# A change to a kernel

A Trainium2 kernel in raw Bass. Each change is traced through the code before it is run; then its result is given, and at the end why.

## The inputs

From the reference program:

~~~python
D_MODEL = 1024
BATCH = 1
SEQ = 256
DEPTH = 2
GRID_W = 64
CTX_LEN = 256
FNET_GROUPS = 4
FNET_GROUP_DIM = 128
FNET_WIDTH = FNET_GROUPS * FNET_GROUP_DIM
NA_HEADS = 8
NA_HEAD_DIM = 64
NA_WIDTH = NA_HEADS * NA_HEAD_DIM
NA_KH = 8
NA_KW = 16
NA_SCALE = NA_HEAD_DIM ** -0.5
MLA_HEADS = 8
MLA_Q_LORA = 256
MLA_KV_LORA = 128
MLA_NOPE_DIM = 64
MLA_ROPE_DIM = 32
MLA_V_DIM = 64
MLA_WIDTH = MLA_HEADS * MLA_V_DIM
MLA_SCALE = (MLA_NOPE_DIM + MLA_ROPE_DIM) ** -0.5
ATTN_BLOCK = 128
ROPE_BASE = 10000.0
N_BRANCH = 3
BRANCH_DIM = 512
FFN_HIDDEN = -(-8 * D_MODEL // (3 * 256)) * 256
NORM_EPS = 1e-5
DEEPNORM_ALPHA = (2 * DEPTH) ** 0.25
DEEPNORM_BETA = (8 * DEPTH) ** -0.25
IN_SIZES = (FNET_WIDTH, NA_WIDTH, NA_WIDTH, NA_WIDTH, MLA_Q_LORA, MLA_KV_LORA, MLA_ROPE_DIM, N_BRANCH * D_MODEL)
IN_DIM = int(sum(IN_SIZES))
IN_OFFSETS = [int(v) for v in np.cumsum(IN_SIZES)[:-1]]
N_MIXERS = 2
N_LAYERS_A = (DEPTH + N_MIXERS - 1) // N_MIXERS
LRU_WIDTH = D_MODEL
def setup_inputs(seed=0):
    out = dict(first_inputs(seed))
    for name, value in second_inputs(seed + 1).items():
        if name != "x":
            out[name + "_2"] = value
    return out
def setup_inputs(seed=0):
    import zlib
    import numpy as np
    out = dict(_drawn_inputs(seed))
    spreads = {}
    factors = {'c_ctx': 3.597,
     'b_mod': 3.173,
     'mla_q_norm_g': 8.0,
     'mla_kv_norm_g': 8.0,
     'w_qr': 4.685,
     'na_rpb': 8.0,
     'norm_mix_g_2': 3.459,
     'lru_b_y_2': 8.0,
     'lru_b_in_2': 6.433,
     'lru_conv_b_2': 5.9,
     'lru_b_a_2': 8.0,
     'lru_b_x_2': 8.0,
     'lru_b_out_2': 22.759,
     'norm_ffn_g_2': 3.703,
     'pool_scale_2': 4.201}
    for name, (base, spread) in spreads.items():
        noise = np.random.default_rng([zlib.crc32(name.encode()), seed]).standard_normal(out[name].shape)
        drawn = base * np.exp(spread * noise) if base else spread * noise
        out[name] = jnp.asarray(drawn.astype(out[name].dtype))
    for name, factor in factors.items():
        out[name] = (out[name] * factor).astype(out[name].dtype)
    return out
~~~

## The kernel

This version passes the check below. Parts that the changes do not touch are left out, as marked.

~~~python
from contextlib import ExitStack
import numpy as np
import concourse.bass as bass
from concourse import mybir
F32 = mybir.dt.float32
F32R = mybir.dt.float32r
ALU = mybir.AluOpType
ACT = mybir.ActivationFunctionType
AX = mybir.AxisListType
P = 128
D = 1024
KT = D // P
SEQ = 256
CTX = 256
TOK = SEQ + CTX
GRID_W = 64
HEADS = 8
# ... lines 18 to 25 left out
RPB_RUN = 5 * 31 + GRID_W
# ... lines 27 to 29 left out
C_POOL = C_DFT + 256 + 512 + 512
C_ALL = C_POOL + 4 * SEQ
# ... lines 32 to 48 left out
    inv = 10000.0 ** (-np.arange(8, dtype=np.float64) / 8)
    ang = np.concatenate([(pos // GRID_W)[:, None] * inv, (pos % GRID_W)[:, None] * inv], 1)
    for half in range(2):
# ... lines 52 to 71 left out
    for half in range(2):
        rows = slice(half * P, half * P + P)
        at = C_DFT + 256 + half * SEQ
# ... lines 75 to 79 left out
class Quiet:
    def done(self, *a, **k):
        return self
    activation = tensor_tensor = tensor_scalar = scalar_tensor_tensor = tensor_copy = tensor_reduce = done
    reciprocal = memset = matmul = transpose = dma_start = wait_ge = then_inc = mul = copy = done
    tensor_tensor_scan = done
class Counts:
    def __init__(self, eng, sems, own, dry=False):
# ... lines 88 to 100 left out
    def at(self, name, further=0):
        return self.value(name, self.start[name] + further)
    def own(self, name):
        return self.value(name, self.count[name])
    def up(self, name, by=1):
        assert name in self.names, name
        self.count[name] += by
        return self.sems[name]
OWN = {
# ... lines 110 to 120 stand in the diff
    offset = [16512]
    def sb(name, shape, dt=F32, at=None):
        size = 4
        for s in shape[1:]:
            size *= s
# ... lines 126 to 130 left out
    X = sb("X", [P, KT, TOK])
    AH_AT = offset[0]
    AH = sb("AH", [P, KT, TOK], F32R)
# ... lines 134 to 140 left out
    YH = sb("YH", [P, 4, TOK], F32R)
    YL = sb("YL", [P, 4, TOK], F32R)
    MACC = sb("MACC", [P, KT, TOK])
    VEC = sb("VEC", [P, 4, P])
# ... lines 145 to 149 left out
    DER = sb("DER", [P, 12, KT])
    SM = sb("SM", [P, 16])
    REG = offset[0]
    def reg(name, at, shape, dt=F32):
        return sb(name, shape, dt, at=REG + 4 * at)
# ... lines 155 to 178 left out
    S1 = reg("S1", 10240, [P, TOK])
# ... lines 180 to 188 left out
                              for j, at in enumerate((AH_AT, AL_AT, YH_AT)))
    VROWS = reg("VROWS", 8192, [P, 4, P])
    GB = reg("GB", 0, [P, KT, SEQ])
    XR = reg("XR", 2048, [P, KT, 260])
    XC = reg("XC", 4128, [P, KT, SEQ])
# ... lines 194 to 203 stand in the diff
    PS = [stack.enter_context(nc.psum_tensor(f"ps{b}", [P, 512], F32)) for b in range(8)]
    sem = {n: stack.enter_context(nc.semaphore(n)) for names in OWN.values() for n in names}
    Y8H, Y8L = (y[:, :, :].rearrange("p a b -> p (a b)").rearrange("p (k n) -> p k n", k=KT) for y in (YH, YL))
    IDENT = CON[:, C_ID:C_ID + P]
    COS = CON[64:96, C_COS:C_COS + SEQ]
# ... lines 209 to 229 left out
    class Side:
        def __init__(self, mat, chunk, per_turn=0):
            self.mat, self.chunk, self.per_turn = mat, chunk, per_turn
        def at(self, K):
            return self.chunk if not self.per_turn or K.turn is None else K.turn * self.per_turn + self.chunk
        def sp(self, e, K, j):
            if K.s("side_rows") + j:
                e.wait_ge(sem["side_rows"], K.at("side_rows", j))
            if K.s("qkv_done"):
                e.wait_ge(sem["qkv_done"], K.at("qkv_done"))
            src = rows(wmod[self.mat])
            c = self.at(K)
            s = src[:, :, c * 512:(c + 1) * 512] if K.turn is None or not self.per_turn else src[:, :, bass.ds(c * 512, 512)]
            e.dma_start(SIDE[:, :, :], s).then_inc(K.up("side_loaded", 16), 16)
# ... lines 244 to 246 left out
                e.wait_ge(sem["side_added"], K.at("side_added", j))
# ... lines 248 to 254 left out
        def act(self, e, K, j):
            e.wait_ge(sem["side_rows"], K.at("side_rows", j + 1))
            e.activation(MODROW[:, :], PS[4][:, :], ACT.Copy).then_inc(K.up("side_row_copied"), 1)
# ... lines 258 to 276 left out
    class Unit:
# ... lines 278 to 282 left out
        tokens = (0, TOK)
        nxt = None
        loaded = False
        ready = None
# ... lines 287 to 305 left out
        def sp(self, e, K):
            if not self.loaded:
                self.load(e, K)
            if self.side:
                self.side.sp(e, K, 0)
# ... lines 311 to 313 left out
                    e.wait_ge(sem["weight_low"], K.at("weight_low", 2 * p - 6))
# ... lines 315 to 320 left out
        def split_dve(self, e, K, m):
# ... lines 322 to 324 left out
            e.tensor_tensor(SL[:, m, 0:kt, :], RAW[p][:, 0:kt, o:o + P], SH[:, m, 0:kt, :].bitcast(F32),
                            ALU.subtract).then_inc(K.up("weight_low"), 1)
        def order(self):
            first = 4 if self.by_k else 2 if self.late else 0
# ... lines 329 to 335 left out
        def pe(self, e, K):
            waited = -1
            if self.side and self.by_k:
                self.side.pe_rows(e, K, 0)
            for m, k in self.order():
                if self.side and (m, k) == (1, 0) and not self.by_k:
                    self.side.pe_rows(e, K, 0)
                if self.side and (m, k) == (3, 0) and not self.by_k:
                    self.side.pe_turn(e, K, 0)
                c0, c1 = self.wide(m)
                ps = PS[m][:, 0:c1 - c0]
                xh, xl = self.moving(m, k, c0, c1)
                if k == 0:
# ... lines 349 to 358 stand in the diff
                if k == self.kt - 1:
                    ins.then_inc(K.up("products"), 1)
            if self.side and self.by_k:
                self.side.pe_turn(e, K, 0)
            fa, fd = K.s("act_read"), K.s("dve_read")
            for m in range(4):
                if self.read[m] == "a":
                    fa += 1
                    K.bank[m] = ("act_read", fa)
# ... lines 368 to 373 stand in the diff
            return 4 if self.hold else m + 1
        def act(self, e, K):
            for m in range(4):
                if self.side and not self.hold and m == (0 if self.by_k else 1):
                    self.side.act(e, K, 0)
                e.wait_ge(sem["products"], K.at("products", self.freed(m)))
# ... lines 380 to 384 left out
        def dve(self, e, K):
            for m in range(4):
                if self.nxt:
                    self.nxt.split_dve(e, K, m)
                e.wait_ge(sem["products"], K.at("products", m + 1))
                self.read_dve(e, K, m)
                if m == 3 and self.side:
                    self.side.dve(e, K, 0)
        def pool(self, e, K):
            pass
# ... lines 395 to 398 left out
    class First:
# ... lines 400 to 402 left out
        def sp(self, e, K):
            self.unit.load(e, K)
# ... lines 405 to 407 left out
        def act(self, e, K):
            for m in range(4):
                self.unit.split_act(e, K, m, 1)
        def dve(self, e, K):
            for m in range(4):
                self.unit.split_dve(e, K, m)
# ... lines 414 to 427 left out
    class Gelu(Copied):
        def read_act(self, e, K, m):
            i = self.tile0 + m
            e.activation(GB[:, i, :], PS[m][:, 0:SEQ], ACT.Gelu_apprx_tanh, bias=vec("lru_b_y_2", i)) \
                .then_inc(K.up("act_read"), 1)
    class Values(Columns):
# ... lines 434 to 437 left out
                e.wait_ge(sem["weight_low"], K.at("weight_low", m - 3))
# ... lines 439 to 451 left out
        def read_act(self, e, K, m):
            e.activation(NV[:, m, :], PS[m][:, :], ACT.Copy).then_inc(K.up("act_read"), 1)
    class Branch(Columns):
# ... lines 455 to 457 left out
        def read_dve(self, e, K, m):
# ... lines 459 to 461 left out
            e.wait_ge(sem["act_read"], K.at("act_read", -4 + m + 1))
            if self.b == 0:
                e.tensor_tensor(acc, ps, gate, ALU.mult).then_inc(K.up("dve_read"), 1)
                return
            tmp = HT[:, m % 2, c0:c1]
            e.tensor_tensor(tmp, ps, gate, ALU.mult).then_inc(K.up("dve_read"), 1)
            e.wait_ge(sem["dve_read"], K.own("dve_read"))
            e.tensor_tensor(acc, acc, tmp, ALU.add).then_inc(K.up("dve_done"), 1)
            e.wait_ge(sem["dve_done"], K.own("dve_done"))
            if self.b == 2:
                e.tensor_copy(HH[:, i, c0:c1], acc).then_inc(K.up("dve_done"), 1)
                e.wait_ge(sem["dve_done"], K.own("dve_done"))
                e.tensor_tensor(HL[:, i, c0:c1], acc, HH[:, i, c0:c1].bitcast(F32), ALU.subtract) \
                    .then_inc(K.up("hidden_low"), 1)
    def stats_pool(e, K, first, tiles, c0, c1, mean, ready):
        for n, k in enumerate(tiles):
            e.wait_ge(sem[ready], K.at(ready, n + 1))
# ... lines 479 to 485 stand in the diff
                if mean:
                    e.tensor_tensor(S1[:, c0:c1], S1[:, c0:c1], z, ALU.add).then_inc(K.up("pool_done"), 1)
                e.tensor_tensor(SQ[:, c0:c1], z, z, ALU.mult).then_inc(K.up("pool_done"), 1)
                e.wait_ge(sem["pool_done"], K.own("pool_done"))
                e.tensor_tensor(S2[:, c0:c1], S2[:, c0:c1], SQ[:, c0:c1], ALU.add).then_inc(K.up("pool_done"), 1)
                e.wait_ge(sem["pool_done"], K.own("pool_done"))
    class Residual(Columns):
        read = "dddd"
        stats = True
        def read_dve(self, e, K, m):
            i = self.tile0 + m
            c0, c1 = self.tokens
            if self.bias:
                tmp = HT[:, m % 2, 0:SEQ]
                e.tensor_scalar(tmp, PS[m][:, 0:SEQ], vec(self.bias, i), self.scale(0, i), ALU.add, ALU.mult) \
                    .then_inc(K.up("dve_done"), 1)
                e.wait_ge(sem["dve_done"], K.own("dve_done"))
                e.tensor_tensor(X[:, i, 0:SEQ], X[:, i, 0:SEQ], tmp, ALU.add).then_inc(K.up("dve_read"), 1)
                return
            for s, c in enumerate(range(c0, c1, SEQ)):
                ins = e.scalar_tensor_tensor(out=X[:, i, c:c + SEQ], in0=PS[m][:, c:c + SEQ], scalar=self.scale(s, i),
                                             in1=X[:, i, c:c + SEQ], op0=ALU.mult, op1=ALU.add)
                ins.then_inc(K.up("dve_read" if c + SEQ == c1 else "dve_done"), 1)
        def dve(self, e, K):
            if self.first and self.stats and K.turn is not None:
                e.wait_ge(sem["pool_done"], K.at("pool_done"))
            if self.prep:
                self.prep(e, K)
            super().dve(e, K)
        def pool(self, e, K):
            if self.stats:
                c0, c1 = self.tokens
                stats_pool(e, K, self.first, range(self.tile0, self.tile0 + 4), c0, c1, self.mean,
                           "dve_read")
    class UpGated(Columns):
        read = "aadd"
        def src(self, K, p):
# ... lines 523 to 529 left out
                e.wait_ge(sem["dve_read"], K.at("dve_read", m - 1))
# ... lines 531 to 537 left out
            e.wait_ge(sem["act_read"], K.at("act_read", j + 1))
            e.tensor_tensor(HT[:, j, c0:c1], PS[m][:, 0:c1 - c0], SG[:, j, c0:c1], ALU.mult).then_inc(K.up("dve_read"), 1)
            e.wait_ge(sem["dve_read"], K.own("dve_read"))
            e.tensor_copy(HH[:, h, c0:c1], HT[:, j, c0:c1]).then_inc(K.up("dve_done"), 1)
            e.wait_ge(sem["dve_done"], K.own("dve_done"))
            e.tensor_tensor(HL[:, h, c0:c1], HT[:, j, c0:c1], HH[:, h, c0:c1].bitcast(F32), ALU.subtract) \
                .then_inc(K.up("hidden_low"), 1)
            e.wait_ge(sem["hidden_low"], K.own("hidden_low"))
    class UpSquared(Columns):
        read = "dddd"
        tokens = (0, SEQ)
# ... lines 549 to 552 left out
            e.wait_ge(sem["act_read"], K.at("act_read", m + 1))
# ... lines 554 to 556 left out
            e.wait_ge(sem["dve_read"], K.own("dve_read"))
            e.tensor_copy(HH[:, h, 0:SEQ], ht).then_inc(K.up("dve_done"), 1)
            e.wait_ge(sem["dve_done"], K.own("dve_done"))
            e.tensor_tensor(HL[:, h, 0:SEQ], ht, HH[:, h, 0:SEQ].bitcast(F32), ALU.subtract).then_inc(K.up("hidden_low"), 1)
# ... lines 561 to 565 left out
        ready = ("hidden_low", True)
# ... lines 567 to 571 left out
    class Norm:
        def __init__(self, tokens=(0, TOK), mean=True, write_x=True, to="a", eps=LN_EPS, stats=False, prep=None,
                     g=None, b=None, sc=None, sh=None, split=False):
# ... lines 575 to 578 left out
        def sp(self, e, K):
            pass
# ... lines 581 to 586 left out
                e.wait_ge(sem["pool_done"], K.at("pool_done"))
            else:
                e.wait_ge(sem["dve_done"], K.at("dve_done"))
# ... lines 590 to 603 left out
                e.tensor_scalar(MU[:, c0:c1], PS[4][:, 0:n], 1.0 / D, None, ALU.mult).then_inc(K.up("dve_done"), 1)
                e.wait_ge(sem["dve_done"], K.own("dve_done"))
                e.tensor_tensor(var, MU[:, c0:c1], MU[:, c0:c1], ALU.mult).then_inc(K.up("dve_done"), 1)
                e.wait_ge(sem["dve_done"], K.own("dve_done"))
                e.scalar_tensor_tensor(out=var, in0=PS[5][:, 0:n], scalar=1.0 / D, in1=var, op0=ALU.mult,
                                       op1=ALU.subtract).then_inc(K.up("dve_done"), 1)
                e.wait_ge(sem["dve_done"], K.own("dve_done"))
                e.tensor_scalar(var, var, 0.0, self.eps, ALU.max, ALU.add).then_inc(K.up("var_done"), 1)
            else:
                e.tensor_scalar(var, PS[5][:, 0:n], 1.0 / D, self.eps, ALU.mult, ALU.add).then_inc(K.up("var_done"), 1)
            e.wait_ge(sem["root_done"], K.at("root_done", 1))
# ... lines 615 to 621 left out
            e.wait_ge(sem["dve_done"], K.own("dve_done"))
# ... lines 623 to 628 left out
                    e.tensor_tensor(t, X[:, k, c0:c1], MU[:, c0:c1], ALU.subtract).then_inc(K.up("dve_done"), 1)
                    e.wait_ge(sem["dve_done"], K.own("dve_done"))
                    e.tensor_tensor(t, t, RSTD[:, c0:c1], ALU.mult).then_inc(K.up("centred"), 1)
                else:
                    e.tensor_tensor(t, X[:, k, c0:c1], RSTD[:, c0:c1], ALU.mult).then_inc(K.up("centred"), 1)
# ... lines 634 to 638 left out
                    e.wait_ge(sem["modulated"], K.at("modulated", k + 1))
                    a = A32[:, k % 2, c0:c1]
                    e.tensor_copy(AH[:, k, c0:c1], a).then_inc(K.up("dve_done"), 1)
                    e.wait_ge(sem["dve_done"], K.own("dve_done"))
                    e.tensor_tensor(AL[:, k, c0:c1], a, AH[:, k, c0:c1].bitcast(F32), ALU.subtract) \
                        .then_inc(K.up("input_low"), 1)
        def act_root(self, e, K):
            c0, c1 = self.tokens
            e.wait_ge(sem["var_done"], K.at("var_done", 1))
            e.activation(VAR[:, c0:c1], VAR[:, c0:c1], ACT.Sqrt).then_inc(K.up("root_done"), 1)
        def act(self, e, K):
# ... lines 650 to 652 left out
            for k in range(KT):
                e.wait_ge(sem["centred"], K.at("centred", k + 1))
                t = NT[:, k % 2, c0:c1]
                if self.write_x:
                    e.activation(X[:, k, c0:c1], t, ACT.Identity, bias=self.b(k), scale=self.g(k)) \
                        .then_inc(K.up("x_normed"), 1)
                if self.to == "a":
                    if k >= 2:
                        e.wait_ge(sem["input_low"], K.at("input_low", k - 1))
                    src = t
                    if self.write_x:
                        e.wait_ge(sem["x_normed"], K.own("x_normed"))
                        src = X[:, k, c0:c1]
                    for s, c in enumerate(range(c0, c1, SEQ)):
                        last = c + SEQ == c1
                        at = c - c0
                        e.activation(A32[:, k % 2, c:c + SEQ], src[:, at:at + SEQ], ACT.Identity,
# ... lines 670 to 676 stand in the diff
        def pool(self, e, K):
            if self.stats:
                c0, c1 = self.tokens
                e.wait_ge(sem["sums_done"], K.at("sums_done", 1))
                stats_pool(e, K, True, range(KT), c0, c1, False, "x_normed")
    class Spread:
        def __init__(self, norm):
            self.norm = norm
        def sp(self, e, K):
            pass
        pool = sp
        def pe(self, e, K):
            self.norm.pe_sums(e, K)
        def act(self, e, K):
            self.norm.act_root(e, K)
        def dve(self, e, K):
            self.norm.dve_spread(e, K)
    class Load:
        def sp(self, e, K):
            pass
        pe = dve = pool = sp
    class LoadTransform(Load):
        def act(self, e, K):
            e.wait_ge(sem["input_low"], K.at("input_low"))
            if K.s("products"):
                e.wait_ge(sem["products"], K.at("products"))
                e.wait_ge(sem["hidden_low"], K.at("hidden_low"))
            e.dma_start(DFT[:, :], const[:, C_DFT:C_DFT + 1280]).then_inc(K.up("constants_loaded", 16), 16)
    class LoadRpb(Load):
        def __init__(self, layer):
            self.layer = layer
        def act(self, e, K):
            e.wait_ge(sem["dve_read"], K.at("dve_read"))
            e.wait_ge(sem["products"], K.at("products"))
            flat = A["na_rpb"].rearrange("l h a b -> (l h a b)")
            for r in range(2):
                first = flat.offset + self.layer * 3720 + 464 - (10 - r) * 31 - 15 - 63
                src = bass.AP(flat.tensor, first, [[1, GRID_W], [465, HEADS], [1, RPB_RUN]])
                e.dma_start(RPB[64 * r:64 * r + 64, :, :], src).then_inc(K.up("rpb_loaded", 16), 16)
# ... lines 716 to 718 left out
        def act(self, e, K):
            e.wait_ge(sem["side_rows"], K.at("side_rows"))
            w_uq, w_qr = (A[n][self.layer].rearrange("(k p) (h c) -> p k h c", p=P, h=HEADS) for n in ("w_uq", "w_qr"))
            for k in range(2):
                e.dma_start(W96[:, k, :, 0:64], w_uq[:, k]).then_inc(K.up("latent_w_loaded", 16), 16)
                e.dma_start(W96[:, k, :, 64:96], w_qr[:, k]).then_inc(K.up("latent_w_loaded", 16), 16)
            e.dma_start(WUK, A["w_uk"][self.layer]).then_inc(K.up("latent_w_loaded", 16), 16)
            e.dma_start(WUV, A["w_uv"][self.layer]).then_inc(K.up("latent_w_loaded", 16), 16)
    class LoadWindows(Load):
        def act(self, e, K):
            e.wait_ge(sem["dve_read"], K.at("dve_read"))
            e.wait_ge(sem["products"], K.at("products"))
            e.wait_ge(sem["hidden_low"], K.at("hidden_low"))
            src = const[:, C_POOL:C_ALL].rearrange("p (g n) -> p g n", g=4)
            e.dma_start(PINV[:, :, :], src).then_inc(K.up("constants_loaded", 16), 16)
# ... lines 734 to 736 left out
        def sp(self, e, K):
            pass
        pool = sp
        def pe(self, e, K):
            e.wait_ge(sem["act_read"], K.at("act_read"))
            e.wait_ge(sem["constants_loaded"], K.at("constants_loaded"))
# ... lines 743 to 750 left out
                            e.wait_ge(sem["branch_low"], K.at("branch_low", 2 * (s - 1) + 2))
# ... lines 752 to 786 left out
        def dve(self, e, K):
            for s in range(self.streams):
                for gp in range(2):
                    e.wait_ge(sem["branch_high"], K.at("branch_high", 2 * s + gp + 1))
                    y = slice(2 * gp, 2 * gp + 2), slice(s * SEQ, (s + 1) * SEQ)
                    e.tensor_tensor(YL[:, y[0], y[1]], PS[4 + gp][:, :].rearrange("p (g n) -> p g n", g=2),
                                    YH[:, y[0], y[1]].bitcast(F32), ALU.subtract).then_inc(K.up("branch_low"), 1)
    class Bias:
        def sp(self, e, K):
            pass
        pe = act = pool = sp
        def dve(self, e, K):
            e.wait_ge(sem["rpb_loaded"], K.at("rpb_loaded"))
            e.wait_ge(sem["act_read"], K.at("act_read"))
            for h in range(HEADS):
                base = RPB[:, h, 0:RPB_RUN]
                skew = bass.AP(base.tensor, base.offset + RPB_RUN - 1, [list(base.ap[0]), [-31, 6], [-1, GRID_W]])
                win = CON[:, C_WIN:C_WIN + GRID_W].unsqueeze(1).to_broadcast([P, 6, GRID_W])
                e.tensor_tensor(BIAS[:, h, :, :], skew, win, ALU.min).then_inc(K.up("bias_done"), 1)
# ... lines 806 to 809 left out
        def sp(self, e, K):
            pass
# ... lines 812 to 823 left out
            e.wait_ge(sem["act_read"], K.at("act_read"))
            if self.kind == "mla":
                e.wait_ge(sem["queries_copied"], K.at("queries_copied"))
                e.wait_ge(sem["rotated_done"], K.at("rotated_done"))
# ... lines 828 to 841 left out
                e.wait_ge(sem["probs_ready"], K.at("probs_ready", n + 1))
# ... lines 843 to 853 left out
                    e.wait_ge(sem["branch_low"], K.at("branch_low", pair - 1))
# ... lines 855 to 880 left out
                e.wait_ge(sem["max_done"], K.at("max_done", n + 1))
# ... lines 882 to 918 left out
                    e.wait_ge(sem["dve_done"], K.own("dve_done"))
# ... lines 920 to 926 left out
                e.wait_ge(sem["dve_done"], K.own("dve_done"))
                pr = PR[:, n % 2, 0:c1 - c0]
                e.tensor_scalar(pr, pr, SM[:, 4 + n % 2:5 + n % 2], None, ALU.mult).then_inc(K.up("probs_ready"), 1)
# ... lines 930 to 947 left out
        def sp(self, e, K):
            pass
# ... lines 950 to 955 left out
            e.wait_ge(sem["act_done"], K.at("act_done", 3))
# ... lines 957 to 962 left out
            e.wait_ge(sem["latent_w_loaded"], K.at("latent_w_loaded"))
            e.wait_ge(sem["rotated_done"], K.at("rotated_done", 1))
            e.wait_ge(sem["root_done"], K.at("root_done", 2))
# ... lines 966 to 973 left out
                    e.wait_ge(sem["keys_copied"], K.at("keys_copied", h - 1))
# ... lines 975 to 1059 left out
        def sp(self, e, K):
            e.dma_start(XIN[:, 0:2, :], A["x"][0].rearrange("(t p) d -> p t d", p=P)) \
                .then_inc(K.up("tokens_loaded", 16), 16)
            e.dma_start(XIN[:, 2:4, :], A["ctx"][0].rearrange("(t p) d -> p t d", p=P)) \
                .then_inc(K.up("tokens_loaded", 16), 16)
            e.wait_ge(sem["dve_done"], K.at("dve_done", 1))
            self.vectors(e, K, VECTORS[13:], "vectors_loaded")
# ... lines 1067 to 1122 left out
        def pool(self, e, K):
            pass
    class EarlySides:
        places = (SIDE, EARLY1, EARLY2, EARLY3)
        def sp(self, e, K):
            for j in range(4):
                e.dma_start(self.places[j][:, :, :], rows(wmod[0])[:, :, j * 512:(j + 1) * 512]) \
                    .then_inc(K.up(f"chunk{j}_loaded", 16), 16)
        def act(self, e, K):
            for j in range(4):
                e.wait_ge(sem["side_rows"], K.at("side_rows", j + 1))
                if j:
                    e.wait_ge(sem["side_turned"], K.at("side_turned", j))
                e.activation(MODROW[:, :], PS[4 + 2 * (j % 2)][:, :], ACT.Copy).then_inc(K.up("side_row_copied"), 1)
        def dve(self, e, K):
# ... lines 1138 to 1140 left out
            for j in range(4):
                e.wait_ge(sem["side_turned"], K.at("side_turned", j + 1))
                bias = VEC[:, t, r + first + 4 * j:r + first + 4 * j + 4].unsqueeze(2).to_broadcast([P, 4, 3])
                e.tensor_tensor(MODT[:, 0, 4 * j:4 * j + 4, :], PS[5][:, 0:12].rearrange("p (q v) -> p q v", v=3), bias,
                                ALU.add).then_inc(K.up("side_added"), 1)
        def pe(self, e, K):
# ... lines 1147 to 1160 left out
            for j in range(4):
# ... lines 1162 to 1164 left out
                if j:
                    e.wait_ge(sem["side_added"], K.at("side_added", j))
# ... lines 1167 to 1171 left out
                K.bank[b] = ("side_row_copied", K.s("side_row_copied") + 4)
            K.bank[5] = ("side_added", K.s("side_added") + 4)
        def pool(self, e, K):
            pass
    DIMS = {1: "a -> a", 2: "a b -> (a b)", 3: "a b c -> (a b c)"}
# ... lines 1177 to 1215 stand in the diff
        def read_act(self, e, K, m):
            i = self.tile0 + m
            e.activation(XR[:, i, 3:3 + SEQ], PS[m][:, 0:SEQ], ACT.Identity, bias=vec("lru_b_in_2", i)) \
                .then_inc(K.up("act_read"), 1)
        def read_dve(self, e, K, m):
            i = self.tile0 + m
            if i == 0:
                e.memset(XR[:, :, 0:3], 0.0).then_inc(K.up("dve_done"), 1)
                e.wait_ge(sem["dve_done"], K.own("dve_done"))
            e.wait_ge(sem["act_read"], K.at("act_read", m + 1))
            xc = XC[:, i, :]
            e.tensor_scalar(xc, XR[:, i, 0:SEQ], vec("lru_conv_w_2", i), vec("lru_conv_b_2", i), ALU.mult, ALU.add) \
                .then_inc(K.up("dve_done"), 1)
            e.wait_ge(sem["dve_done"], K.own("dve_done"))
            for t in range(1, 4):
                e.scalar_tensor_tensor(out=xc, in0=XR[:, i, t:t + SEQ], scalar=vec("lru_conv_w_2", 8 * t + i),
                                       in1=xc, op0=ALU.mult, op1=ALU.add).then_inc(K.up("dve_done"), 1)
                e.wait_ge(sem["dve_done"], K.own("dve_done"))
            e.tensor_copy(Y8H[:, i, :], xc).then_inc(K.up("dve_done"), 1)
            e.wait_ge(sem["dve_done"], K.own("dve_done"))
            e.tensor_tensor(Y8L[:, i, :], xc, Y8H[:, i, :].bitcast(F32), ALU.subtract).then_inc(K.up("hidden_low"), 1)
# ... lines 1237 to 1247 stand in the diff
            i = 4 * self.u + m
            e.activation(self.dst[:, i, :], PS[m][:, 0:SEQ], ACT.Sigmoid, bias=vec(self.bias, i)) \
                .then_inc(K.up("act_read"), 1)
    class PoolBlocks(Blocks, Residual):
        read = "dddd"
        src = Blocks.src
# ... lines 1254 to 1292 stand in the diff
        def pe(self, e, K):
            for b in range(4):
                reader, count = K.bank[b]
                e.wait_ge(sem[reader], K.value(reader, count))
            e.wait_ge(sem["x_normed"], K.at("x_normed"))
            for t in range(2):
                for half in range(2):
                    for j in range(4):
                        ins = e.transpose(PS[2 * t + half][:, j * P:(j + 1) * P],
                                          OUTT[:, 4 * half + j, t * P:(t + 1) * P], IDENT)
                    ins.then_inc(K.up("x_turned"), 1)
        def dve(self, e, K):
            for n in range(0, 4, 2):
                e.wait_ge(sem["x_turned"], K.at("x_turned", n + 1))
                e.tensor_copy(OUTS[:, n // 2, 0:512], PS[n][:, :]).then_inc(K.up("copied_out"), 1)
        def act(self, e, K):
            for n in range(1, 4, 2):
                e.wait_ge(sem["x_turned"], K.at("x_turned", n + 1))
                e.activation(OUTS[:, n // 2, 512:1024], PS[n][:, :], ACT.Copy).then_inc(K.up("act_done"), 1)
        def sp(self, e, K):
            for t in range(2):
                e.wait_ge(sem["copied_out"], K.at("copied_out", t + 1))
                e.wait_ge(sem["act_done"], K.at("act_done", t + 1))
                e.dma_start(out[0].rearrange("(t p) d -> p t d", p=P)[:, t, :], OUTS[:, t, :]) \
                    .then_inc(K.up("out_done", 16), 16)
            e.wait_ge(sem["out_done"], K.at("out_done", 32))
    class LruConst:
        def sp(self, e, K):
            pass
# ... lines 1322 to 1345 left out
        def act(self, e, K):
            e.wait_ge(sem["lambda_done"], K.at("lambda_done", 1))
            e.activation(DER[:, 8, :], DER[:, 8, :], ACT.Exp, scale=-1.0).then_inc(K.up("silu_done"), 1)
# ... lines 1349 to 1390 left out
    for l in range(2):
# ... lines 1392 to 1395 left out
        if l == 0:
            norm = Norm(tokens=tok, g=lambda k: DER[:, 0, k:k + 1], b=lambda k: DER[:, 1, k:k + 1], split=True,
                        sc=lambda s, k: DER[:, 2 + s, k:k + 1], sh=lambda s, k: mod(0, 0, s, k),
# ... lines 1399 to 1406 left out
        def merge(b):
            for half in range(2):
# ... lines 1409 to 1411 left out
                seq.append(Branch(w=A["w_branch"][l][b], cols=(half * 512, half * 512 + 256), tokens=tok, b=b,
                                  half=half, ready=("branch_low", False)))
        merge(0)
        seq.append(Copied(w=wi[l], cols=(512, 768), tokens=tok, side=next_side(it), scale=NA_SCALE,
                          dst=lambda m, N=N: NQ[:, m, 0:N]))
        seq.append(Copied(w=wi[l], cols=(1024, 1280), side=next_side(it), dst=lambda m: NK[:, m, :]))
        seq.append(LoadRpb(l))
        seq.append(Values(w=wi[l], cols=(1536, 1792), side=next_side(it)))
        seq.append(Bias())
        seq.append(Attention("na", streams))
        merge(1)
# ... lines 1423 to 1428 stand in the diff
        merge(2)
        for half in range(2):
            seq.append(Residual(w=A["w_out"][l], cols=(half * 512, half * 512 + 256), tokens=tok, rhs=(HH, HL),
                                ready=("hidden_low", True), late=4 if half == 0 else 0, side=next_side(it), tile0=4 * half, first=half == 0,
                                scale=lambda s, i: DER[:, 4 + s, i:i + 1], prep=prep_gain(l, 2, streams) if half == 0 else None))
        seq.append(Norm(tokens=tok, g=lambda k: DER[:, 0, k:k + 1], b=lambda k: DER[:, 1, k:k + 1],
                        sc=lambda s, k: DER[:, 2 + s, k:k + 1], sh=lambda s, k, l=l: mod(l, 3, s, k),
                        prep=prep_ln("ln1_g", "ln1_b", 8 * l, ALPHA, l, 4, streams)))
        assert next(it, None) is None, "a modulation chunk has no place"
        def down(krow, kt, half, per, side, last):
            return Down(w=A["w_ffn_down"][l], cols=(half * 512, half * 512 + 256), tokens=tok, krow=krow, kt=kt,
                        rhs_count=kt, per_turn=per, side=side, tile0=4 * half, first=half == 0, stats=last, late=0 if half else 2,
                        scale=lambda s, i: DER[:, 4 + s, i:i + 1],
# ... lines 1442 to 1450 left out
        seq.append(Norm(tokens=tok, g=lambda k: DER[:, 0, k:k + 1], b=lambda k: DER[:, 1, k:k + 1],
                        sc=lambda s, k: DER[:, 2 + s, k:k + 1], sh=lambda s, k: mod(1, 0, s, k),
                        to=None if final else "a", stats=final,
                        prep=prep_ln("ln2_g", "ln2_b", 8 * l, 1.0 if final else ALPHA, None if final else 1, 1, 2)))
    lat = (0, SEQ)
    def rms(gname, row, mat, chunk, **kw):
        return Norm(tokens=lat, mean=False, write_x=False, eps=RMS_EPS, sc=lambda s, k: DER[:, 2, k:k + 1],
                    sh=lambda s, k: mod(mat, chunk, 2, k), prep=prep_rms(gname, row, mat, chunk + 1), **kw)
    def mlp(layer):
        w1, w2 = A["ffn_w1_2"][layer], A["ffn_w2_2"][layer]
        def part(base, per, first, last=False):
            units = [UpSquared(by_k=first and u == 0, w=w1, cols=(base * P + 512 * u, base * P + 512 * u + 256), per_turn=per * P, h0=4 * u,
                               ready=("input_low", True)) for u in range(2)]
            units += [Down(w=w2, cols=(half * 512, half * 512 + 256), tokens=lat, krow=base, kt=8, per_turn=per,
                           tile0=4 * half, first=half == 0, stats=last, mean=False, rhs_count=8,
                           late=0 if half else 4,
                           scale=lambda s, i: mod(2 + layer, 5, 2, i)) for half in range(2)]
            return units
        seq.extend(part(0, 0, True))
# ... lines 1470 to 1485 stand in the diff
    seq.append(rms("norm_mix_g_2", 8, 3, 0, to="pool"))
    seq.append(LoadWindows())
    seq.append(Pooling())
    pool_units = [PoolBlocks(w=A["pool_w_2"][0], u=u, tile0=4 * u, first=u == 0, mean=False, prep=prep_pool if u == 0 else None,
                             scale=lambda s, i: DER[:, 3, i:i + 1]) for u in range(2)]
    seq += pool_units
    seq.append(rms("norm_ffn_g_2", 8, 3, 3))
    mlp(1)
    seq.append(Norm(tokens=lat, mean=False, write_x=False, eps=RMS_EPS, to="out", g=lambda k: vec("final_norm_g_2", k)))
    seq.append(Finish())
# ... lines 1496 to 1574 left out
def kernel(**inputs):
# ... lines 1576 to 1587 left out
    const = nc.dram_tensor("in_constants", (P, C_ALL), F32, kind="ExternalInput").ap()
# ... lines 1589 to 1592 left out
~~~

## The check

Each version is built for the chip and then run in the instruction-level simulator with its race detector on. The run must end, and the outputs must be finite and agree with the reference within bounds. A version can fail by a data race, a semaphore race, a deadlock, NaN or inf, wrong values, a read of memory that it has not written, or a refusal by the build. The simulator fills memory that was never written with NaN and refuses most reads of bytes that still belong to an earlier tile.

## Change 1, to the kernel above

~~~diff
--- before.py
+++ after.py
@@ -110,11 +110,11 @@
     "sp": ["pair0_loaded", "pair1_loaded", "tokens_loaded", "vectors_loaded", "chunk0_loaded", "chunk1_loaded",
            "chunk2_loaded", "chunk3_loaded", "side_loaded", "out_done"],
     "act": ["weight_high", "act_read", "side_row_copied", "act_done", "x_normed", "modulated", "root_done", "exp_done", "turned_copied", "branch_high", "features_copied", "queries_copied", "constants_loaded",
-            "rpb_loaded", "latent_w_loaded", "silu_done", "decay_done"],
-    "dve": ["weight_low", "dve_read", "side_added", "dve_done", "centred", "input_low", "one_minus_a2", "max_done", "probs_ready", "branch_low", "keys_copied", "hidden_low", "var_done", "rotated_done",
+            "rpb_loaded", "latent_w_loaded", "silu_done", "decay_done", "decay_squared"],
+    "dve": ["weight_low", "dve_read", "side_added", "dve_done", "centred", "input_low", "one_minus_a2", "scanned", "pooled", "max_done", "probs_ready", "branch_low", "keys_copied", "hidden_low", "var_done", "rotated_done",
             "lambda_done", "bias_done", "latent_normed", "copied_out"],
     "pe": ["products", "side_rows", "side_turned", "sums_done", "scores_done", "probs_turned", "values_done", "features_done", "tokens_done", "squares_summed", "qkv_done", "rotary_done", "x_turned", "vectors_turned"],
-    "pool": ["pool_done"],
+    "pool": ["pool_done", "gated_done", "pooled_last"],
 }
 def build(nc, A, out, const):
     stack = ExitStack()
@@ -194,10 +194,10 @@
     LA = reg("LA", 6176, [P, KT, SEQ])
     LT = reg("LT", 8224, [P, KT, SEQ])
     GI = reg("GI", 10272, [P, KT, SEQ])
-    PA = reg("PA", 2048, [P, KT, SEQ])
-    PS1 = reg("PS1", 4096, [P, KT, SEQ + 16])
-    PS2 = reg("PS2", 6272, [P, KT, SEQ + 16])
-    PINV = reg("PINV", 8448, [P, 4, SEQ])
+    PA = reg("PA", 2048, [P, KT, 16 + SEQ])
+    PS1 = reg("PS1", 4224, [P, KT, 16 + SEQ])
+    PS2 = reg("PS2", 6400, [P, KT, 16 + SEQ])
+    PINV = reg("PINV", 8576, [P, 4, SEQ])
     OUTT = reg("OUTT", 2048, [P, KT, SEQ])
     OUTS = reg("OUTS", 4096, [P, 2, D])
     assert offset[0] + 53248 <= 229344, offset[0]
@@ -349,10 +349,11 @@
                     e.wait_ge(sem["weight_low"], K.at("weight_low", m - 3))
                     reader, count = K.bank[m]
                     e.wait_ge(sem[reader], K.value(reader, count))
-                if k > waited and self.ready:
+                part = self.part(m, k)
+                if part > waited and self.ready:
                     producer, per_k = self.ready
-                    e.wait_ge(sem[producer], K.at(producer, k + 1 - self.rhs_count if per_k else 0))
-                    waited = k
+                    e.wait_ge(sem[producer], K.at(producer, part + 1 - self.rhs_count if per_k else 0))
+                    waited = part
                 e.matmul(ps, SH[:, m, k, :], xh, start=k == 0, stop=False)
                 e.matmul(ps, SH[:, m, k, :], xl, start=False, stop=False)
                 ins = e.matmul(ps, SL[:, m, k, :], xh, start=False, stop=k == self.kt - 1)
@@ -368,6 +369,8 @@
                 else:
                     fd += 1
                     K.bank[m] = ("dve_read", fd)
+        def part(self, m, k):
+            return k
         def moving(self, m, k, c0, c1):
             return self.rhs[0][:, k, c0:c1], self.rhs[1][:, k, c0:c1]
         def freed(self, m):
@@ -479,7 +482,7 @@
             z = X[:, k, c0:c1]
             if first and n == 0:
                 if mean:
-                    e.tensor_copy(S1[:, c0:c1], z).then_inc(K.up("pool_done"), 1)
+                    e.tensor_tensor(S1[:, c0:c1], z, z, ALU.max).then_inc(K.up("pool_done"), 1)
                 e.tensor_tensor(S2[:, c0:c1], z, z, ALU.mult).then_inc(K.up("pool_done"), 1)
                 e.wait_ge(sem["pool_done"], K.own("pool_done"))
             else:
@@ -670,7 +673,7 @@
                                      bias=self.sh(s, k), scale=self.sc(s, k)) \
                             .then_inc(K.up("modulated" if last else "act_done"), 1)
                 if self.to == "pool":
-                    e.activation(PA[:, k, :], t, ACT.Identity, bias=self.sh(0, k), scale=self.sc(0, k)) \
+                    e.activation(PA[:, k, 16:16 + SEQ], t, ACT.Identity, bias=self.sh(0, k), scale=self.sc(0, k)) \
                         .then_inc(K.up("x_normed"), 1)
                 if self.to == "out":
                     e.activation(OUTT[:, k, :], t, ACT.Copy, scale=self.g(k)).then_inc(K.up("x_normed"), 1)
@@ -1177,39 +1180,59 @@
     class Lru:
         def sp(self, e, K):
             pass
-        pe = pool = sp
+        pe = sp
         def act(self, e, K):
             e.wait_ge(sem["lambda_done"], K.at("lambda_done"))
             e.wait_ge(sem["act_read"], K.own("act_read"))
+            for half in (range(0, 4), range(4, 8)):
+                for k in half:
+                    e.activation(LT[:, k, :], LA[:, k, :], ACT.Tanh, scale=DER[:, 7, k:k + 1]) \
+                        .then_inc(K.up("act_done"), 1)
+                e.wait_ge(sem["act_done"], K.own("act_done"))
+                for k in half:
+                    e.activation(LA[:, k, :], LA[:, k, :], ACT.Exp, scale=DER[:, 6, k:k + 1]) \
+                        .then_inc(K.up("decay_done"), 1)
+                for k in half:
+                    e.wait_ge(sem["decay_done"], K.at("decay_done", k + 1))
+                    e.activation(XR[:, k, 0:SEQ], LA[:, k, :], ACT.Square).then_inc(K.up("decay_squared"), 1)
+                for k in half:
+                    e.wait_ge(sem["one_minus_a2"], K.at("one_minus_a2", k + 1))
+                    e.activation(LT[:, k, :], LT[:, k, :], ACT.Sqrt).then_inc(K.up("root_done"), 1)
+        def pool(self, e, K):
             for k in range(KT):
-                e.activation(LT[:, k, :], LA[:, k, :], ACT.Tanh, scale=DER[:, 7, k:k + 1]).then_inc(K.up("act_done"), 1)
-            e.wait_ge(sem["act_done"], K.own("act_done"))
+                e.wait_ge(sem["act_read"], K.at("act_read", k - 7))
+                e.tensor_tensor(GI[:, k, :], GI[:, k, :], XC[:, k, :], ALU.mult).then_inc(K.up("gated_done"), 1)
+        def dve(self, e, K):
+            for half in (range(0, 4), range(4, 8)):
+                for k in half:
+                    e.wait_ge(sem["decay_squared"], K.at("decay_squared", k + 1))
+                    e.scalar_tensor_tensor(out=LT[:, k, :], in0=XR[:, k, 0:SEQ], scalar=1.0, in1=LT[:, k, :], op0=ALU.add,
+                                           op1=ALU.mult).then_inc(K.up("one_minus_a2"), 1)
+                for k in half:
+                    e.wait_ge(sem["root_done"], K.at("root_done", k + 1))
+                    e.wait_ge(sem["gated_done"], K.at("gated_done", k + 1))
+                    e.tensor_tensor(GI[:, k, :], GI[:, k, :], LT[:, k, :], ALU.mult).then_inc(K.up("dve_done"), 1)
+                    e.wait_ge(sem["dve_done"], K.own("dve_done"))
+                    e.tensor_tensor_scan(XC[:, k, :], LA[:, k, :], GI[:, k, :], 0.0, ALU.mult, ALU.add) \
+                        .then_inc(K.up("scanned"), 1)
+    class LruOut:
+        def sp(self, e, K):
+            pass
+        pe = sp
+        def pool(self, e, K):
             for k in range(KT):
-                e.activation(LA[:, k, :], LA[:, k, :], ACT.Exp, scale=DER[:, 6, k:k + 1]).then_inc(K.up("decay_done"), 1)
-            e.wait_ge(sem["one_minus_a2"], K.at("one_minus_a2", 1))
-            e.activation(LT[:, :, :], LT[:, :, :], ACT.Sqrt).then_inc(K.up("decay_done"), 1)
+                e.wait_ge(sem["scanned"], K.at("scanned", k - 7))
+                if k >= 4:
+                    e.wait_ge(sem["act_read"], K.at("act_read", k - 7))
+                e.tensor_tensor(XC[:, k, :], XC[:, k, :], GB[:, k, :], ALU.mult).then_inc(K.up("gated_done"), 1)
+        def act(self, e, K):
+            e.wait_ge(sem["products"], K.at("products"))
+            for k in range(KT):
+                e.wait_ge(sem["gated_done"], K.at("gated_done", k + 1))
+                e.activation(AH[:, k, 0:SEQ], XC[:, k, :], ACT.Copy).then_inc(K.up("modulated"), 1)
         def dve(self, e, K):
-            e.wait_ge(sem["act_read"], K.at("act_read"))
-            e.tensor_tensor(GI[:, :, :], GI[:, :, :], XC[:, :, :], ALU.mult).then_inc(K.up("dve_done"), 1)
-            e.wait_ge(sem["dve_done"], K.own("dve_done"))
-            e.wait_ge(sem["decay_done"], K.at("decay_done", KT))
-            e.tensor_tensor(XC[:, :, :], LA[:, :, :], LA[:, :, :], ALU.mult).then_inc(K.up("dve_done"), 1)
-            e.wait_ge(sem["dve_done"], K.own("dve_done"))
-            e.scalar_tensor_tensor(out=LT[:, :, :], in0=XC[:, :, :], scalar=1.0, in1=LT[:, :, :], op0=ALU.add,
-                                   op1=ALU.mult).then_inc(K.up("one_minus_a2"), 1)
-            e.wait_ge(sem["one_minus_a2"], K.own("one_minus_a2"))
-            e.wait_ge(sem["decay_done"], K.at("decay_done", KT + 1))
-            e.tensor_tensor(GI[:, :, :], GI[:, :, :], LT[:, :, :], ALU.mult).then_inc(K.up("dve_done"), 1)
-            e.wait_ge(sem["dve_done"], K.own("dve_done"))
             for k in range(KT):
-                e.tensor_tensor_scan(XC[:, k, :], LA[:, k, :], GI[:, k, :], 0.0, ALU.mult, ALU.add) \
-                    .then_inc(K.up("dve_done"), 1)
-            e.wait_ge(sem["dve_done"], K.own("dve_done"))
-            e.tensor_tensor(XC[:, :, :], XC[:, :, :], GB[:, :, :], ALU.mult).then_inc(K.up("dve_done"), 1)
-            e.wait_ge(sem["dve_done"], K.own("dve_done"))
-            e.tensor_copy(AH[:, :, 0:SEQ], XC[:, :, :]).then_inc(K.up("dve_done"), 1)
-            e.wait_ge(sem["dve_done"], K.own("dve_done"))
-            for k in range(KT):
+                e.wait_ge(sem["modulated"], K.at("modulated", k + 1))
                 e.tensor_tensor(AL[:, k, 0:SEQ], XC[:, k, :], AH[:, k, 0:SEQ].bitcast(F32), ALU.subtract) \
                     .then_inc(K.up("input_low"), 1)
     class Conv(Copied):
@@ -1237,11 +1260,13 @@
     class Blocks(Columns):
         kt = 2
         tokens = (0, SEQ)
-        ready = ("hidden_low", False)
+        ready = ("hidden_low", True)
         def src(self, K, p):
             return rows(self.w[2 * self.u + p])
+        def part(self, m, k):
+            return 2 * (2 * self.u + m // 2) + k
         def moving(self, m, k, c0, c1):
-            i = 2 * (2 * self.u + m // 2) + k
+            i = self.part(m, k)
             return Y8H[:, i, :], Y8L[:, i, :]
     class GateBlocks(Blocks):
         def read_act(self, e, K, m):
@@ -1254,39 +1279,54 @@
     class Pooling:
         def sp(self, e, K):
             pass
-        pe = pool = act = sp
+        pe = sp
+        def group(self, e, K, g, done):
+            lo, last = 2 * g, 16 + SEQ
+            e.wait_ge(sem["x_normed"], K.at("x_normed", lo + 2 - KT))
+            a = PA
+            for j in range(g + 1):
+                lag, o = 1 << j, (PS1, PS2)[j % 2]
+                e.tensor_tensor(o[:, lo:lo + 2, 16:last], a[:, lo:lo + 2, 16:last],
+                                a[:, lo:lo + 2, 16 - lag:last - lag], ALU.add).then_inc(K.up(done), 1)
+                e.wait_ge(sem[done], K.own(done))
+                a = o
+            inv = PINV[:, g, :].unsqueeze(1).to_broadcast([P, 2, SEQ])
+            o = a[:, lo:lo + 2, 16:last]
+            e.tensor_tensor(o, o, inv, ALU.mult).then_inc(K.up(done), 1)
+            e.wait_ge(sem[done], K.own(done))
+            e.tensor_tensor(o, o, PA[:, lo:lo + 2, 16:last], ALU.subtract) \
+                .then_inc(K.up("pooled_last" if g == 3 else "pooled"), 1)
+        def result(self, g):
+            return (PS1, PS2)[g % 2][:, 2 * g:2 * g + 2, 16:16 + SEQ]
         def dve(self, e, K):
-            e.memset(PS1[:, :, 0:16], 0.0).then_inc(K.up("dve_done"), 1)
+            def low(g):
+                e.wait_ge(sem["modulated"], K.at("modulated", g + 1))
+                for j in range(2):
+                    high = Y8H[:, 2 * g + j, :].bitcast(F32)
+                    e.tensor_tensor(Y8L[:, 2 * g + j, :], self.result(g)[:, j, :], high, ALU.subtract) \
+                        .then_inc(K.up("hidden_low"), 1)
+            for buf in (PA, PS1, PS2):
+                e.memset(buf[:, :, 0:16], 0.0).then_inc(K.up("dve_done"), 1)
             e.wait_ge(sem["dve_done"], K.own("dve_done"))
-            e.memset(PS2[:, :, 0:16], 0.0).then_inc(K.up("dve_done"), 1)
-            e.wait_ge(sem["dve_done"], K.own("dve_done"))
-            e.wait_ge(sem["x_normed"], K.at("x_normed"))
             e.wait_ge(sem["constants_loaded"], K.at("constants_loaded"))
-            last = 16 + SEQ
-            src = None
+            self.group(e, K, 0, "dve_done")
+            self.group(e, K, 1, "dve_done")
+            low(0)
+            self.group(e, K, 2, "dve_done")
+            for g in range(1, 4):
+                low(g)
+        def pool(self, e, K):
+            e.wait_ge(sem["dve_done"], K.at("dve_done", 3))
+            e.wait_ge(sem["constants_loaded"], K.at("constants_loaded"))
+            self.group(e, K, 3, "gated_done")
+        def act(self, e, K):
+            e.wait_ge(sem["products"], K.at("products"))
             for g in range(4):
-                lag, lo = 1 << g, 2 * g
-                a = PA if g == 0 else (PS1, PS2)[(g + 1) % 2]
-                o = (PS1, PS2)[g % 2]
-                if g == 0:
-                    e.tensor_copy(PS2[:, :, 16:last], PA[:, :, :]).then_inc(K.up("dve_done"), 1)
-                    e.wait_ge(sem["dve_done"], K.own("dve_done"))
-                    a = PS2
-                e.tensor_tensor(o[:, lo:8, 16:last], a[:, lo:8, 16:last], a[:, lo:8, 16 - lag:last - lag],
-                                ALU.add).then_inc(K.up("dve_done"), 1)
-                e.wait_ge(sem["dve_done"], K.own("dve_done"))
-                inv = PINV[:, g, :].unsqueeze(1).to_broadcast([P, 2, SEQ])
-                e.tensor_tensor(o[:, lo:lo + 2, 16:last], o[:, lo:lo + 2, 16:last], inv, ALU.mult) \
-                    .then_inc(K.up("dve_done"), 1)
-                e.wait_ge(sem["dve_done"], K.own("dve_done"))
-                e.tensor_tensor(PA[:, lo:lo + 2, :], o[:, lo:lo + 2, 16:last], PA[:, lo:lo + 2, :],
-                                ALU.subtract).then_inc(K.up("dve_done"), 1)
-                e.wait_ge(sem["dve_done"], K.own("dve_done"))
-                e.tensor_copy(Y8H[:, lo:lo + 2, :], PA[:, lo:lo + 2, :]).then_inc(K.up("dve_done"), 1)
-                e.wait_ge(sem["dve_done"], K.own("dve_done"))
-                e.tensor_tensor(Y8L[:, lo:lo + 2, :], PA[:, lo:lo + 2, :], Y8H[:, lo:lo + 2, :].bitcast(F32),
-                                ALU.subtract).then_inc(K.up("hidden_low"), 1)
-                e.wait_ge(sem["hidden_low"], K.own("hidden_low"))
+                if g < 3:
+                    e.wait_ge(sem["pooled"], K.at("pooled", g + 1))
+                else:
+                    e.wait_ge(sem["pooled_last"], K.at("pooled_last", 1))
+                e.activation(Y8H[:, 2 * g:2 * g + 2, :], self.result(g), ACT.Copy).then_inc(K.up("modulated"), 1)
     class Finish:
         def pool(self, e, K):
             pass
@@ -1423,6 +1463,8 @@
         small = Compressed(w=wi[l], cols=(2048, 2304), offs=(0, P, 0, 64), tokens=tok,
                        dst=lambda m, N=N: (CQ[:, 0, 0:N], CQ[:, 1, 0:N], CKV[:, :], KR[:, :])[m])
         seq.append(LoadLatentWeights(l))
+        if l == 1:
+            seq.append(LruConst())
         seq.append(small)
         seq.append(Latent(l, N))
         seq.append(Attention("mla", streams))
@@ -1470,16 +1512,16 @@
         seq.append(("loop", 2, part(8, 8, False)))
         seq.extend(part(24, 0, False, True))
     seq.append(rms("norm_mix_g_2", 0, 2, 0))
-    for half in range(2):
-        seq.append(Gelu(w=A["lru_w_y_2"][0], cols=(half * 512, half * 512 + 256), tokens=lat, ready=("input_low", True),
-                        tile0=4 * half, by_k=half == 0))
-    seq += [Conv(w=A["lru_w_in_2"][0], cols=(half * 512, half * 512 + 256), tokens=lat, tile0=4 * half) for half in range(2)]
+    seq += [Conv(w=A["lru_w_in_2"][0], cols=(half * 512, half * 512 + 256), tokens=lat, tile0=4 * half,
+                 ready=("input_low", True), by_k=half == 0) for half in range(2)]
+    gelu = [Gelu(w=A["lru_w_y_2"][0], cols=(half * 512, half * 512 + 256), tokens=lat, tile0=4 * half)
+            for half in range(2)]
+    seq.append(gelu[0])
     seq += [GateBlocks(w=A["lru_w_a_2"][0], u=u, dst=LA, bias="lru_b_a_2") for u in range(2)]
     seq += [GateBlocks(w=A["lru_w_x_2"][0], u=u, dst=GI, bias="lru_b_x_2") for u in range(2)]
-    seq.append(LruConst())
-    seq.append(Lru())
+    seq += [Lru(), gelu[1], LruOut()]
     seq += [Residual(w=A["lru_w_out_2"][0], cols=(half * 512, half * 512 + 256), tokens=lat, tile0=4 * half,
-                     first=half == 0, mean=False, bias="lru_b_out_2", ready=("input_low", True),
+                     first=half == 0, mean=False, bias="lru_b_out_2", ready=("input_low", True), by_k=half == 0,
                      scale=lambda s, i: mod(2, 2, 2, i)) for half in range(2)]
     seq.append(rms("norm_ffn_g_2", 0, 2, 3))
     mlp(0)
~~~

### Trace

1. The hunks, in diff order.
- `OWN`: adds `decay_squared` (act), `scanned` and `pooled` (dve), `gated_done` and `pooled_last` (pool).
- Layout: `PA` grows to 8 x 272 words; `PS1`, `PS2` and `PINV` move up 128 words.
- `pe`: waits are indexed by `part(m, k)` instead of `k`.
- `stats_pool`: the first S1 copy becomes `max(z, z)`.
- Norm `to="pool"`: writes `PA[:, k, 16:272]`.
- `Lru`: split over act, dve and pool, with halves on act and dve; the new `LruOut` writes XC, AH and AL.
- `Blocks`: `ready` becomes per part.
- `Pooling`: split over dve, pool and act.
- `LruConst`: moved into layer 1. The order becomes Conv, gelu[0], gates, Lru, gelu[1], LruOut, Residual.

2. Layout in words. `PA` is 2048 + 2176 = 4224, `PS1` ends at 6400, `PS2` at 8576 and `PINV` at 9600. They touch and do not overlap. The region is 53248/4 = 13312 words, so nothing leaves it. `S1` begins at 10240, above 9600. The placements of NT, A32 and RSTD are in left-out lines, so whether words 9472 to 9600 hold one of them cannot be read here.

3. Ownership. `up` asserts `name in self.names`. Act raises `decay_done`, `decay_squared`, `root_done`, `act_done`, `modulated`. Dve raises `one_minus_a2`, `scanned`, `pooled`, `hidden_low`, `input_low`. Pool raises `gated_done`, `pooled_last`. Each stands in its own list. `Quiet` has every method used, so the counting pass works too.

4. `part`. For the base class it returns k, so other units are unchanged. For Blocks u=0, m=0..3, the parts are 0,1,0,1,2,3,2,3; for u=1 they are 4 to 7. With `waited` rising, the waits are `hidden_low` at part + 1 - rhs_count. With the default count of 8 (its line is left out), part 0 needs one of eight and part 7 all eight. Conv raises `hidden_low` once per tile i in 0..7, and Gelu raises none, so tile i is complete when the PE reads `Y8H[:, i, :]`. The x gates start from the same count, so they see it as met.

5. Is S1 still right with `max(z, z)`? It returns z, and the increment count stays one. GpSimd reads X and writes S1, both SBUF, so the operands are legal.

6. Conv now runs first after the norm. Could act's XR writes or the dve memset of `XR[:, :, 0:3]` hit norm temporaries still in use? Both follow a `products` wait. In by_k order the product of a bank ends at k=7, after `input_low` reached its eighth value. That increment follows act's `modulated` and dve's reads. All norm accesses are therefore ordered before it. Gelu later reads AH and AL, already waited for by the PE.

7. Lru, act, k=0..3: Tanh LA to LT, wait own `act_done`, Exp in place on LA, wait `decay_done` k+1, Square to XR, then Sqrt after `one_minus_a2` k+1. Is XR free? Its last readers are Conv's dve operations, finished before `hidden_low`; the gates' PE waits on that, and act waits on the gates' products. Is LT's Tanh visible to dve? Act waited for all four before Exp, and dve waits `decay_squared` k+1.

8. Lru, pool: for k=0 the wait is `act_read` start - 7, which is the first of the eight x-gate reads; k=7 needs the last. GI[:, k] is written by exactly that activation. XC[:, k] was finished by Conv before `hidden_low`. The product is raised as `gated_done` k+1.

9. Lru, dve second loop. It waits `root_done` k+1 and `gated_done` k+1, multiplies GI by LT, waits own `dve_done`, and scans into XC. Pool's read of XC[:, k] is behind `gated_done`; LA's Exp is behind `decay_squared`. The automatic DRAIN does not make a same-engine write then read safe on VectorE, according to the Trainium skill's page "VectorE: DVE Perf Modes"; the `dve_done` wait orders this pair. For k=4, the second half uses `K.at(..., 5)`, matching the cumulative counts. Could the halves deadlock? Act's squares 1..4 precede its wait on dve, dve's first loop needs only those, and act's half two needs nothing from dve before its own squares. The chain advances. The formula (a*a + 1) * tanh is the old one.

10. LruOut, pool: `scanned` k-7 from a start of eight, so k=0 needs one scan. For k=4, `act_read` at -3 is gelu[1]'s first read, which writes GB tile 4. GB tiles 0..3 come from gelu[0], before the gate reads that pool already waited for in Lru. Act waits all `products`, so gelu[1] has finished reading AH and AL before act overwrites AH; dve's AL write waits `modulated` k+1 and inherits that. Residual waits `input_low` at k+1-8. AL equals XC minus the rounded AH, so an act copy in place of a dve copy loses nothing.

11. The dve waits on act removed from `Lru` went with whole-tile operations: `act_read`, `decay_done` KT and KT+1. Each has a per-k substitute in steps 7 to 9. In Residual, `HT` writes come after dve has waited for `modulated` 8, so act is finished with LT.

12. Pooling halos. Three memsets of `[:, :, 0:16]`, three `dve_done`; dve waits own, pool waits `K.at("dve_done", 3)`. Act's PA writes start at column 16, so they are disjoint. PS1 and PS2 halos were already cleared before `x_normed`, but their addresses shift 128 words; no printed temporary lies there.

13. Pooling groups. g=0: `x_normed` at -6, two tiles; one add with lag 1, result in PS1. g=3: lags 1, 2, 4, 8 through PS1, PS2, PS1, PS2; `result(3)` is PS2. Lag 8 reads columns 8 to 264, inside the tile, and of these columns 8 to 15 are zeroed. The windows are 2, 4, 8 and 16, as before. Rows are 2g and 2g+1, so pool's rows 6,7 never meet dve's 0..5. Each step waits its own counter, which also meets the GpSimd page's rule against relying on consecutive Pool instructions.

14. Act waits `products`, then `pooled` 1, 2, 3 and `pooled_last` 1. `low(0)` waits `modulated` 1, which needs only `pooled` 1, raised before it. `low(3)` waits `modulated` 4, which needs pool, and pool needs no later dve work. No cycle forms. `hidden_low` rises twice per group in tile order, matching Blocks' parts.

15. LruConst in layer 1. Lru waits `lambda_done` at its start, and DER rows 6 and 7 must live through later norms. Printed uses touch rows 0 to 5 only. The bodies of `prep_ln`, `prep_gain` and `prep_rms` are left out, so a scratch use of rows 6 or 7 is not decidable here.

16. Weighing. No printed access is left unordered and no wait exceeds its supply. The riskiest new access is scan's overwrite of XC while pool multiplies from it; `e.wait_ge(sem["gated_done"], K.at("gated_done", k + 1))` closes it. The remaining exposure is the unseen DER rows and buffer addresses. The forecast is a pass.

Verdict before the run: it passes the check (chance of passing: 77 in 100).

### Result

The version was refused by the build.

~~~text
AssertionError: tensor_tensor on nc.gpsimd: max with in0 dt.float32, in1 dt.float32 and out dt.float32 has no Pool-engine datapath: with a floating-point out the Pool engine runs only pow, or add, subtract and mult on floating-point inputs (neuron-cc: NCC_IBIR766 "the Pool engine only supports pow/add/subtract/mult for float TensorTensor", or NCC_IXCG966 / NCC_IXCG083 when in0 is a 32- or 64-bit integer); use nc.vector.tensor_tensor
  line 1615, in _: program("pool", pool)
  line 1584, in program: program_of(section, engine)(eng, K)
  line 521, in pool: stats_pool(e, K, self.first, range(self.tile0, self.tile0 + 4), c0, c1, self.mean,
  line 485, in stats_pool: e.tensor_tensor(S1[:, c0:c1], z, z, ALU.max).then_inc(K.up("pool_done"), 1)
~~~

## Trying a fix

The message refuses `max` with in0, in1 and out all float32 on `nc.gpsimd`: with a floating-point out that engine runs only pow, add, subtract and mult. The trace back goes from `Residual.pool` to `stats_pool` and its line `e.tensor_tensor(S1[:, c0:c1], z, z, ALU.max)`. It is reached when `mean` is true at the first tile, where the change replaced a `tensor_copy`. Step 5 checked memories and value, not the operation. A repair can start S1 as an exact copy of z on Pool, with one `pool_done` increment. The old `tensor_copy` does that. Moving the `max` to VectorE, as the message suggests, would need new ordering against Pool's sums. The other printed Pool `tensor_tensor` lines, in `stats_pool`, `Lru`, `LruOut` and `group`, use only add, subtract or mult.

~~~diff
--- before.py
+++ after.py
@@ -483,5 +483,5 @@
             if first and n == 0:
                 if mean:
-                    e.tensor_tensor(S1[:, c0:c1], z, z, ALU.max).then_inc(K.up("pool_done"), 1)
+                    e.tensor_copy(S1[:, c0:c1], z).then_inc(K.up("pool_done"), 1)
                 e.tensor_tensor(S2[:, c0:c1], z, z, ALU.mult).then_inc(K.up("pool_done"), 1)
                 e.wait_ge(sem["pool_done"], K.own("pool_done"))
~~~

The restored line built and passed in the version before the change, and it keeps one `pool_done` increment and the same bytes read and written, so no count or space total moves. The rest of the change has not yet been simulated. A second fault could show in the shifted `PS1`, `PS2` and `PINV`, in the DER rows held across layer 1, or in the new order around `Conv`; the printed waits appear to cover their accesses, so a pass is more likely. Chance of passing: 80 in 100.

The patched version passed the check.

The run confirms that the patched version builds and passes the simulator with its race detector; it was not run on a chip. The patch cures the fault for the check and gives up one line of the change, the `max` start of `S1`. The shifted buffers and the reordered units passed together, and no run tested those hunks alone. No other printed Pool line needs mending.

## Why change 1 failed

The operations a Pool `tensor_tensor` may run depend on its dtypes; that rule comes from the build's own message. `X` takes the default F32 of `sb` and `S1` that of `reg`, and the printed callers of `stats_pool` are `pool` bodies, so here the rule applies. Before the change the first tile was copied by `tensor_copy`, to which this limit on `tensor_tensor` does not apply. Equality of value, max(z, z) being z, gave no protection.

On a chip. The build refuses this version, so no program exists and nothing reaches a chip.

The trace in hindsight. Step 5 went wrong. It concluded "GpSimd reads X and writes S1, both SBUF, so the operands are legal". It checked the memory and the value, and assumed that the engine has this operation for float inputs. Every other `tensor_tensor` printed in Pool code, the new ones in `Lru`, `LruOut` and `Pooling.group` included, uses mult, add or subtract; max was the one exception and called for a test of its own.

Step 16 inherits the error: it names the unseen DER rows and buffer addresses as the remaining exposure, while the printed `ALU.max` line stopped the build.

Step 12 is too broad where it says "no printed temporary lies there": `XC`, `LA` and `LT` are printed at words that `PS1` and `PS2` take. The sentence holds only for printed buffers in use at that time, since the last printed uses of those three come before `mlp(0)`.

Step 15 is also too broad where it says "Printed uses touch rows 0 to 5 only". `LruConst` prints `DER[:, 8, :]`, and `Lru` reads `DER[:, 6, k:k + 1]` and `DER[:, 7, k:k + 1]`. The sentence holds only for the printed uses outside `LruConst` and `Lru`.

To carry over. When a change puts a different ALU operation, or other dtypes, on the Pool engine, check the operation together with the dtypes, apart from memory and value: a float32 max in `tensor_tensor` is refused there, while pow, add, subtract and mult are accepted.
